# A change to a kernel

A Trainium2 kernel in Tile for eight cores. Each change is traced through the code before it is run; then its result is given, and at the end why.

## The reference

~~~python
import jax, jax.numpy as jnp
from jax import lax
import numpy as np
D_MODEL = 1024
BATCH = 1
SEQ = 1024
DEPTH = 1
CONV_DIM = D_MODEL
CONV_KERNEL = 31
POOL_DIM = D_MODEL
POOL_WINDOWS = (2, 4, 8, 16)
N_POOL_GROUPS = len(POOL_WINDOWS)
POOL_GROUP_DIM = POOL_DIM // N_POOL_GROUPS
POOL_OUT_GROUP_DIM = D_MODEL // N_POOL_GROUPS
D_FF = 2816
FFN_KERNEL = 3
IN_COLS = 2 * CONV_DIM + POOL_DIM + 2 * D_MODEL
EPS = 1e-6
kernel_name = "hybrid_gated_conformer_pool_block"
def rmsnorm(x, g):
    xf = x.astype(jnp.float32)
    y = xf * lax.rsqrt(jnp.mean(xf * xf, axis=-1, keepdims=True) + EPS)
    return (y * g.astype(jnp.float32)).astype(x.dtype)
def layernorm(x, g, b):
    xf = x.astype(jnp.float32)
    mu = jnp.mean(xf, axis=-1, keepdims=True)
    var = jnp.mean(jnp.square(xf - mu), axis=-1, keepdims=True)
    y = (xf - mu) * lax.rsqrt(var + EPS)
    return (y * g.astype(jnp.float32) + b.astype(jnp.float32)).astype(x.dtype)
def causal_dwconv(x, w, b):
    k, c = w.shape
    xp = jnp.pad(x, ((0, 0), (k - 1, 0), (0, 0)))
    y = lax.conv_general_dilated(
        xp, w[:, None, :].astype(x.dtype), window_strides=(1,), padding="VALID",
        dimension_numbers=("NWC", "WIO", "NWC"), feature_group_count=c)
    return y + b
def conformer_conv_branch(val, gate, dw_w, dw_b, ln_g, ln_b, w_out):
    u = val * jax.nn.sigmoid(gate)
    u = causal_dwconv(u, dw_w, dw_b)
    u = layernorm(u, ln_g, ln_b)
    u = jax.nn.silu(u)
    return jnp.einsum("bsc,cd->bsd", u, w_out)
def pool_branch(u, w_groups, scale):
    b, s, _ = u.shape
    uf = u.astype(jnp.float32).reshape(b, s, N_POOL_GROUPS, POOL_GROUP_DIM)
    cs = jnp.cumsum(uf, axis=1)
    pos1 = jnp.arange(1, s + 1, dtype=jnp.float32)[None, :, None]
    outs = []
    for g, w in enumerate(POOL_WINDOWS):
        c = cs[:, :, g]
        lag = jnp.pad(c[:, : s - w], ((0, 0), (w, 0), (0, 0)))
        cnt = jnp.minimum(pos1, float(w))
        outs.append((c - lag) / cnt - uf[:, :, g])
    pooled = jnp.stack(outs, axis=2).astype(u.dtype)
    y = jnp.einsum("bsgc,gcd->bsgd", pooled, w_groups).reshape(b, s, D_MODEL)
    return y * scale
def gdfn(h, w_up, dw_w, dw_b, w_down):
    u = jnp.einsum("bsd,df->bsf", h, w_up)
    u = causal_dwconv(u, dw_w, dw_b)
    a, g = jnp.split(u, 2, axis=-1)
    return jnp.einsum("bsf,fd->bsd", jax.nn.gelu(a) * g, w_down)
def setup_float32(seed: int = 0) -> dict:
    key = jax.random.key(0)
    ks = jax.random.split(key, 20)
    f32 = jnp.float32
    nrm = lambda k, shape: jax.random.normal(k, shape, f32)
    L, D = DEPTH, D_MODEL
    return {
        "x": nrm(ks[0], (BATCH, SEQ, D)),
        "w_in": nrm(ks[1], (L, D, IN_COLS)) * D ** -0.5,
        "b_in": nrm(ks[2], (L, IN_COLS)) * 0.02,
        "conv_dw_w": nrm(ks[3], (L, CONV_KERNEL, CONV_DIM)) * CONV_KERNEL ** -0.5,
        "conv_dw_b": nrm(ks[4], (L, CONV_DIM)) * 0.02,
        "conv_ln_g": 1.0 + 0.05 * nrm(ks[5], (L, CONV_DIM)),
        "conv_ln_b": 0.02 * nrm(ks[6], (L, CONV_DIM)),
        "conv_w_out": nrm(ks[7], (L, CONV_DIM, D)) * CONV_DIM ** -0.5,
        "pool_w": nrm(ks[8], (L, N_POOL_GROUPS, POOL_GROUP_DIM, POOL_OUT_GROUP_DIM)) * POOL_GROUP_DIM ** -0.5,
        "pool_scale": 1.0 + 0.05 * nrm(ks[9], (L, D)),
        "mix_w_out": nrm(ks[10], (L, D, D)) * D ** -0.5,
        "norm_mix": 1.0 + 0.05 * nrm(ks[11], (L, D)),
        "ffn_w_up": nrm(ks[12], (L, D, 2 * D_FF)) * D ** -0.5,
        "ffn_dw_w": nrm(ks[13], (L, FFN_KERNEL, 2 * D_FF)) * FFN_KERNEL ** -0.5,
        "ffn_dw_b": nrm(ks[14], (L, 2 * D_FF)) * 0.02,
        "ffn_w_down": nrm(ks[15], (L, D_FF, D)) * D_FF ** -0.5,
        "norm_ffn": 1.0 + 0.05 * nrm(ks[16], (L, D)),
        "norm_final": 1.0 + 0.05 * nrm(ks[17], (D,)),
    }
def reference_float32(x, w_in, b_in, conv_dw_w, conv_dw_b, conv_ln_g, conv_ln_b, conv_w_out,
              pool_w, pool_scale, mix_w_out, norm_mix, ffn_w_up, ffn_dw_w, ffn_dw_b,
              ffn_w_down, norm_ffn, norm_final):
    c0 = CONV_DIM
    c1 = 2 * CONV_DIM
    c2 = c1 + POOL_DIM
    c3 = c2 + D_MODEL
    for l in range(DEPTH):
        h = rmsnorm(x, norm_mix[l])
        proj = jnp.einsum("bsd,dc->bsc", h, w_in[l]) + b_in[l]
        conv_val, conv_gate = proj[..., :c0], proj[..., c0:c1]
        pool_in = proj[..., c1:c2]
        gate_a = jax.nn.sigmoid(proj[..., c2:c3])
        gate_b = jax.nn.sigmoid(proj[..., c3:])
        ya = conformer_conv_branch(conv_val, conv_gate, conv_dw_w[l], conv_dw_b[l],
                                   conv_ln_g[l], conv_ln_b[l], conv_w_out[l])
        yb = pool_branch(pool_in, pool_w[l], pool_scale[l])
        merged = gate_a * ya + gate_b * yb
        x = x + jnp.einsum("bsd,de->bse", merged, mix_w_out[l])
        h = rmsnorm(x, norm_ffn[l])
        x = x + gdfn(h, ffn_w_up[l], ffn_dw_w[l], ffn_dw_b[l], ffn_w_down[l])
    return rmsnorm(x, norm_final)
_drawn_inputs = setup_float32
def setup_float32(seed=0):
    import zlib
    import numpy as np
    out = dict(_drawn_inputs(seed))
    spreads = {}
    factors = {'b_in': 6.445,
     'conv_dw_b': 4.413,
     'conv_ln_g': 2.858,
     'conv_ln_b': 8.0,
     'ffn_dw_b': 4.066,
     'pool_scale': 3.492,
     'norm_ffn': 2.711}
    for name, (base, spread) in spreads.items():
        noise = np.random.default_rng([zlib.crc32(name.encode()), seed]).standard_normal(out[name].shape)
        drawn = base * np.exp(spread * noise) if base else spread * noise
        out[name] = __import__('jax').numpy.asarray(drawn.astype(out[name].dtype))
    for name, factor in factors.items():
        out[name] = (out[name] * factor).astype(out[name].dtype)
    return out
def setup_inputs():
    return {k: jnp.asarray(v).astype(jnp.bfloat16) for k, v in setup_float32(0).items()}
def reference(**inputs):
    out = reference_float32(**{k: v.astype(jnp.float32) for k, v in inputs.items()})
    return jax.tree.map(lambda v: v.astype(jnp.bfloat16), out)
~~~

## The kernel

This version passes the check below.

~~~python
import concourse.bass as bass
from concourse import mybir
BF = mybir.dt.bfloat16
F32 = mybir.dt.float32
ACT = mybir.ActivationFunctionType
ALU = mybir.AluOpType
ENG = mybir.EngineType
GROUPS = [list(range(8))]
EPS = 1e-6
T = 1024
D = 1024
KW = 31
NS = 36
FS = 352
FB = [(0, 128), (128, 128), (256, 96)]
MESH = ("core_a", "core_b", "hbm")
def input_shard_spec():
    return {
        "x": (None, MESH, None),
        "conv_dw_w": (None, None, MESH),
        "conv_dw_b": (None, MESH),
        "ffn_w_down": (None, MESH, None),
    }
def kernel(tc, ins, outs):
    with (
        tc.sbuf_pool(name="sb", bufs=1) as sb,
        tc.sbuf_pool(name="wk", bufs=2) as wk,
        tc.psum_pool(name="ps", bufs=8) as psp,
        tc.manual_schedule(),
    ):
        _body(tc, tc.nc, ins, outs[0], ins["x"][0], sb, wk, psp)
def _body(tc, nc, ins, out, x, sb, wk, psp):
    def bank(shape, name, dt=F32):
        return psp.tile(shape, dt, tag="ps", name=name)
    epsx = sb.tile([128, 2], F32, name="epsx")
    nc.vector.memset(epsx[:, 0:1], D * EPS)
    nc.vector.memset(epsx[:, 1:2], EPS)
    dum = sb.tile([128, 8], F32, name="dum")
    def preload(func, col, src=None):
        src = epsx[:, 0:1] if src is None else src
        p = src.shape[0]
        nc.scalar.activation(dum[0:p, col:col + 1], src, func, scale=0.0, bias=epsx[0:p, 0:1])
    xo = sb.tile([128, D], BF, name="xo")
    nc.sync.dma_start(out=xo[:], in_=x[:, :])
    va0 = sb.tile([8, 128], BF, name="va0")
    nc.scalar.dma_start(out=va0[:], in_=ins["norm_mix"][0].rearrange("(k p) -> k p", p=128))
    cw = sb.tile([KW, 128], BF, name="cw")
    nc.scalar.dma_start(out=cw[:], in_=ins["conv_dw_w"][0])
    preload(ACT.Sqrt, 0)
    pid_s = nc.sync.partition_id()
    w_in = ins["w_in"][0].rearrange("(k p) n -> p k n", p=128)
    w_own = [sb.tile([128, 8, 128], BF, name=f"wown{j}") for j in range(3)]
    def load_w(j):
        nc.sync.dma_start(out=w_own[j][:], in_=w_in[:, :, bass.ds(pid_s * 128 + j * 1024, 128)])
    load_w(1)
    load_w(0)
    va1 = sb.tile([6, 128], BF, name="va1")
    b3 = ins["b_in"][0, 0:3072].rearrange("(j r p) -> j r p", r=8, p=128)
    b2 = ins["b_in"][0, 3072:5120].rearrange("(r j p) -> r j p", r=8, p=128)
    nc.sync.dma_start(out=va1[0:3, :], in_=b3[:, bass.ds(pid_s, 1), :].rearrange("j o p -> (j o) p"))
    nc.sync.dma_start(out=va1[3:5, :], in_=b2[bass.ds(pid_s, 1), :, :].rearrange("o j p -> (o j) p"))
    nc.sync.dma_start(out=va1[5:6, :], in_=ins["conv_dw_b"][:])
    load_w(2)
    ident = sb.tile([128, 128], BF, name="ident")
    nc.gpsimd.memset(ident[:], 0.0)
    nc.gpsimd.affine_select(
        out=ident[:], in_=ident[:], compare_op=ALU.not_equal, fill=1.0, base=0,
        pattern=[[-1, 128]], channel_multiplier=1,
    )
    ident32 = sb.tile([128, 128], BF, name="ident32")
    nc.vector.tensor_scalar_mul(ident32[:], ident[:], 32.0)
    identf = sb.tile([128, 128], F32, name="identf")
    nc.vector.tensor_copy(identf[:], ident[:])
    onesm = sb.tile([128, 128], BF, name="onesm")
    nc.vector.memset(onesm[:], 1.0 / 1024.0)
    onesf = sb.tile([128, 128], F32, name="onesf")
    nc.vector.memset(onesf[:], 1.0)
    nhalf = sb.tile([128, 2], F32, name="nhalf")
    nc.vector.memset(nhalf[:], -0.5)
    hT = [sb.tile([128, 8, 2, 128], BF, name=f"hT{q}", tag=f"hT{q}") for q in range(4)]
    u_ph = sb.tile([128, 4, 256], BF, name="u_ph")
    u4 = sb.tile([128, 4, 264], BF, name="u4")
    nc.vector.memset(u4[:, :, 0:8], 0.0)
    snd_p = sb.tile([128, 8, 144], BF, name="snd_p")
    snd_u = sb.tile([128, 8, 128], BF, name="snd_u")
    snd_g = sb.tile([128, 8, 2, 128], BF, name="snd_g")
    rcv_p = sb.tile([128, 8, 144], BF, name="rcv_p")
    rcv_u = sb.tile([128, 8, 128], BF, name="rcv_u")
    rcv_g = sb.tile([128, 8, 2, 128], BF, name="rcv_g")
    nc.vector.memset(snd_p[:, 0, 0:16], 0.0)
    et = sb.tile([128, 4, NS, 32], BF, name="et", tag="et")
    va_t = sb.tile([128, 8], F32, name="va_t")
    va_b = sb.tile([128, 6], F32, name="va_b")
    def to_columns(dst, src, n):
        pt = bank([128, 64], "ps_t", BF)
        nc.tensor.transpose(pt[:, 0:n], src[0:n, :], ident[0:n, 0:n])
        nc.vector.tensor_copy(dst[:, 0:n], pt[:, 0:n])
    def norm_send(cc, src, ssum, gcol, hs, dst, sems, nm):
        sr = sb.tile([128, 2], F32, name=f"sr{nm}")
        nc.scalar.activation(sr[:, 0:1], ssum, ACT.Sqrt, bias=epsx[:, 0:1])
        nc.vector.reciprocal(sr[:, 1:2], sr[:, 0:1])
        dt = sb.tile([128, 128], BF, name=f"diag{nm}")
        nc.vector.tensor_scalar_mul(dt[:], ident32[:], sr[:, 1:2])
        pss = []
        for q in range(4):
            ps = bank([128, 2, 128], "ps_x")
            for kk in range(2):
                k = 2 * q + kk
                nc.tensor.matmul(
                    ps[:, kk, :], lhsT=src[:, 128 * k:128 * k + 128], rhs=dt[:], start=True, stop=True
                )
            pss.append(ps)
        for q in range(4):
            nc.vector.tensor_scalar_mul(hs[q][:, 0, :], pss[q][:, 0, :], gcol(2 * q))
            nc.scalar.activation(hs[q][:, 1, :], pss[q][:, 1, :], ACT.Copy, scale=gcol(2 * q + 1))
            cc.remote_dma_broadcast_einops(
                dst[q][:], hs[q][:], remote_sem=sems[q], repeat="R p k t -> S p R k t"
            )
        for q in range(4):
            cc.wait_inc(sems[q], 16, acquire=[dst[q][:]])
    def rhs_h(k, h):
        return hT[k // 2][:, 4 * h:4 * h + 4, k % 2, :]
    def proj(lhs, h, name):
        ps = bank([128, 512], name)
        for k in range(8):
            nc.tensor.matmul(ps[:], lhsT=lhs(k), rhs=rhs_h(k, h), start=(k == 0), stop=(k == 7))
        return ps
    def uout(h, pg, pv):
        sg = wk.tile([128, 512], BF, name="sg", tag="sg")
        nc.scalar.activation(sg[:], pg[:], ACT.Sigmoid, bias=va_b[:, 1:2])
        nc.vector.scalar_tensor_tensor(
            out=u_ph[:, :, 128 * h:128 * h + 128].rearrange("p q m -> p m q"),
            in0=pv[:].rearrange("p (m q) -> p m q", q=4), scalar=va_b[:, 0:1],
            in1=sg[:].rearrange("p (m q) -> p m q", q=4), op0=ALU.add, op1=ALU.mult,
        )
    def build_taps():
        cwr = sb.tile([KW, 4, 4, 32], BF, name="cwr")
        nc.vector.tensor_copy(
            cwr[:], cw[:].rearrange("k (g c) -> k g c", g=4).unsqueeze(2).to_broadcast([KW, 4, 4, 32])
        )
        rev = sb.tile([KW, 39], BF, name="rev")
        nc.gpsimd.memset(rev[:], 0.0)
        nc.gpsimd.affine_select(
            out=rev[:], in_=rev[:], compare_op=ALU.not_equal, fill=1.0, base=-33,
            pattern=[[1, 39]], channel_multiplier=1,
        )
        mk = sb.tile([128, 32], BF, name="mk")
        nc.gpsimd.tensor_tensor(mk[:], ident[:, 0:32], ident[:, 32:64], ALU.add)
        nc.gpsimd.tensor_tensor(mk[:], mk[:], ident[:, 64:96], ALU.add)
        nc.gpsimd.tensor_tensor(mk[:], mk[:], ident[:, 96:128], ALU.add)
        ps = bank([128, 4, 39], "ps_w")
        for g in range(4):
            nc.tensor.matmul(
                ps[:, g, :], lhsT=cwr[:, g, :, :].rearrange("k q c -> k (q c)"), rhs=rev[:],
                start=True, stop=True,
            )
        wt = sb.tile([128, 4, NS], F32, name="wt")
        for q in range(4):
            sl = slice(32 * q, 32 * q + 32)
            nc.vector.tensor_copy(wt[sl, :, :], ps[sl, :, 3 - q:39 - q])
        for g in range(4):
            nc.gpsimd.tensor_tensor(
                et[:, g, :, :], mk[:].unsqueeze(1).to_broadcast([128, NS, 32]),
                wt[:, g, :].unsqueeze(2).to_broadcast([128, NS, 32]), ALU.mult,
            )
        return mk
    def shuffle_in(h):
        ps = bank([128, 4, 128], "ps_si")
        for g in range(4):
            for q in range(4):
                nc.tensor.matmul(
                    ps[32 * q:32 * q + 32, g, :], lhsT=ident[:, 32 * g:32 * g + 32],
                    rhs=u_ph[:, q, 128 * h:128 * h + 128], start=True, stop=True, skip_group_check=True,
                )
        nc.vector.tensor_copy(u4[:, 0:2, 8 + 128 * h:136 + 128 * h], ps[:, 0:2, :])
        nc.scalar.copy(u4[:, 2:4, 8 + 128 * h:136 + 128 * h], ps[:, 2:4, :])
    def conv(h):
        ps = bank([128, 4, 128], "ps_c")
        for g in range(4):
            for j in range(9):
                nc.tensor.matmul(
                    ps[:, g, :], lhsT=et[:, g, 4 * j:4 * j + 4, :].rearrange("p s c -> p (s c)"),
                    rhs=u4[:, g, 8 + 128 * h - j:136 + 128 * h - j], start=(j == 0), stop=(j == 8),
                )
        y4 = wk.tile([128, 4, 128], BF, name="y4", tag="y4")
        nc.vector.tensor_copy(y4[:, 0:2, :], ps[:, 0:2, :])
        nc.scalar.copy(y4[:, 2:4, :], ps[:, 2:4, :])
        return y4
    def shuffle_out(h, y4):
        ps = bank([128, 4, 128], "ps_so")
        for p in range(4):
            for g in range(4):
                nc.tensor.matmul(
                    ps[32 * g:32 * g + 32, p, :], lhsT=ident[:, 32 * p:32 * p + 32],
                    rhs=y4[:, g, :], start=True, stop=True, skip_group_check=True,
                )
        nc.vector.tensor_scalar_add(
            snd_u[:, 4 * h:4 * h + 4, :].rearrange("c s (m p) -> c (s m) p", p=4),
            ps[:].rearrange("c p m -> c m p"), va_b[:, 5:6],
        )
    def pool_corr():
        corr = sb.tile([128, 8, 4, 16], F32, name="corr")
        io = sb.tile([128, 16], F32, name="io")
        nc.gpsimd.iota(io[:], pattern=[[1, 16]], base=1, channel_multiplier=0, allow_small_or_imprecise_dtypes=True)
        nc.gpsimd.memset(corr[:], 1.0)
        for g in range(4):
            w = float(2 << g)
            nc.vector.tensor_scalar(corr[:, 0, g, :], io[:], w, 1.0 / w, op0=ALU.min, op1=ALU.mult)
            nc.vector.reciprocal(corr[:, 0, g, :], corr[:, 0, g, :])
        pid_v = nc.vector.partition_id()
        cor = sb.tile([128, 4, 16], F32, name="cor")
        nc.vector.tensor_copy(cor[:], corr[:, bass.ds(pid_v, 1), :, :].rearrange("p o g t -> p (o g) t"))
        return cor
    def pool_sums():
        sums = []
        prev = rcv_p
        for g in range(4):
            sh = 1 << g
            n = 8 - 2 * g
            lo = 2 * sh - 1
            cur = sb.tile([128, n, 144], F32, name=f"sum{g}", tag=f"sum{g}")
            off = 0 if g == 0 else 2
            nc.gpsimd.tensor_tensor(
                cur[:, :, lo:144], prev[:, off:off + n, lo:144], prev[:, off:off + n, lo - sh:144 - sh], ALU.add
            )
            sums.append(cur)
            prev = cur
        return sums
    def pool_fix(sums):
        for g in range(4):
            nc.gpsimd.tensor_tensor(
                sums[g][:, 0:2, 16:32], sums[g][:, 0:2, 16:32],
                cor[:, g, :].unsqueeze(1).to_broadcast([128, 2, 16]), ALU.mult
            )
    def pool_out(g):
        nc.vector.scalar_tensor_tensor(
            out=pooled[:, 2 * g:2 * g + 2, :], in0=sums[g][:, 0:2, 16:144], scalar=1.0 / (2 << g),
            in1=rcv_p[:, 2 * g:2 * g + 2, 16:144], op0=ALU.mult, op1=ALU.subtract,
        )
    with tc.collective(
        replica_groups=GROUPS, shared_outs=[t[:] for t in hT] + [rcv_p[:], rcv_u[:], rcv_g[:]], sems=7
    ) as cc:
        to_columns(va_t, va0, 8)
        ss = sb.tile([128, 1], F32, name="ss")
        junk = wk.tile([128, D], BF, name="junk", tag="junk")
        nc.scalar.activation(junk[:], xo[:], ACT.Square, accum_out=ss[:])
        hs0 = [sb.tile([128, 2, 128], BF, name=f"hsa{q}", tag=f"hs{q}") for q in range(4)]
        norm_send(cc, xo, ss[:], lambda k: va_t[:, k:k + 1], hs0, hT, cc.sems[0:4], "a")
        to_columns(va_b, va1, 6)
        mk = build_taps()
        cor = pool_corr()
        preload(ACT.Sigmoid, 1, hs0[3][:, 1, 0:1])
        pgv = [[bank([128, 512], "ps_gv") for h in range(2)] for j in range(2)]
        for k in range(8):
            for j in (1, 0):
                for h in range(2):
                    nc.tensor.matmul(
                        pgv[j][h][:], lhsT=w_own[j][:, k, :], rhs=rhs_h(k, h), start=(k == 0), stop=(k == 7)
                    )
        vb = sb.tile([24, 128], BF, name="vb")
        w_gab = sb.tile([128, 8, 256], BF, name="w_gab")
        w_p = sb.tile([128, 4, 2, 256], BF, name="w_p")
        ps_b = sb.tile([128, D], BF, name="ps_b")
        w_u = sb.tile([128, 8, 2, FS], BF, name="w_u")
        w_d = sb.tile([128, 3, D], BF, name="w_d")
        vf = sb.tile([4, 2, FS], BF, name="vf")
        gfr = sb.tile([128, 256], BF, name="gfr")
        nc.vector.tensor_copy(w_gab[0:1, 0, 0:1], hT[3][0:1, 7, 1, 0:1])
        nc.sync.dma_start(out=w_gab[:], in_=w_in[:, :, bass.ds(pid_s * 256 + 3072, 256)])
        for i, n in enumerate(("conv_ln_g", "conv_ln_b", "norm_ffn")):
            nc.sync.dma_start(out=vb[8 * i:8 * i + 8, :], in_=ins[n][0].rearrange("(k p) -> k p", p=128))
        def load_full(t, name, parts):
            v = ins[name][0].rearrange("(k p) n -> p k n", p=128)
            n = 8 // parts
            for h in range(parts):
                nc.sync.dma_start(out=t[:, n * h:n * h + n, :], in_=v[:, n * h:n * h + n, :])
        nc.sync.dma_start(out=w_p[:], in_=ins["pool_w"][0].rearrange("g (k p) n -> p g k n", p=128))
        nc.sync.dma_start(out=ps_b[:], in_=ins["pool_scale"][0:1, :].to_broadcast([128, D]))
        w_o = sb.tile([128, 8, D], BF, name="w_o", tag="w_o")
        load_full(w_o, "conv_w_out", 4)
        w_m = sb.tile([128, 8, D], BF, name="w_m", tag="w_m")
        for j in range(2):
            nc.sync.dma_start(out=vf[0:3, j, :], in_=ins["ffn_dw_w"][0, :, bass.ds(pid_s * FS + 2816 * j, FS)])
            nc.sync.dma_start(out=vf[3:4, j, :], in_=ins["ffn_dw_b"][:, bass.ds(pid_s * FS + 2816 * j, FS)])
        for e in range(4):
            nc.sync.dma_start(
                out=gfr[32 * e:32 * e + 32, :],
                in_=ins["norm_final"][256 * e:256 * e + 256].unsqueeze(0).to_broadcast([32, 256]),
            )
        def load_ffn():
            up_v = ins["ffn_w_up"][0].rearrange("(k p) n -> p k n", p=128)
            for k in range(0, 8, 2):
                for j in range(2):
                    nc.sync.dma_start(
                        out=w_u[:, k:k + 2, j, :], in_=up_v[:, k:k + 2, bass.ds(pid_s * FS + 2816 * j, FS)]
                    )
            wd_v = ins["ffn_w_down"][0]
            nc.sync.dma_start(out=w_d[:, 0:2, :], in_=wd_v[0:256, :].rearrange("(k p) n -> p k n", p=128))
            nc.sync.dma_start(out=w_d[0:96, 2, :], in_=wd_v[256:352, :])
        for h in range(2):
            uout(h, pgv[1][h], pgv[0][h])
        pp0 = proj(lambda k: w_own[2][:, k, :], 0, "ps_p")
        shuffle_in(0)
        nc.scalar.activation(
            snd_p[:, 0:4, 16:144], pp0[:].rearrange("p (s t) -> p s t", s=4), ACT.Identity, bias=va_b[:, 2:3]
        )
        pp1 = proj(lambda k: w_own[2][:, k, :], 1, "ps_p")
        shuffle_in(1)
        nc.scalar.activation(
            snd_p[:, 4:8, 16:144], pp1[:].rearrange("p (s t) -> p s t", s=4), ACT.Identity, bias=va_b[:, 2:3]
        )
        nc.vector.tensor_copy(snd_p[:, 1:8, 0:16], snd_p[:, 0:7, 128:144])
        cc.remote_dma_broadcast_einops(
            rcv_p[:], snd_p[:], remote_sem=cc.sems[4], rearrange="R p S f -> S p R f"
        )
        cc.wait_inc(cc.sems[4], 16, acquire=[rcv_p[:]])
        y0 = conv(0)
        nc.gpsimd.tensor_copy(w_m[0:1, 0, 0:1], rcv_p[0:1, 0, 0:1])
        load_full(w_m, "mix_w_out", 4)
        sums = pool_sums()
        y1 = conv(1)
        def gab(j, h):
            ps = proj(lambda k: w_gab[:, k, 128 * j:128 * j + 128], h, "ps_g")
            nc.scalar.activation(
                snd_g[:, 4 * h:4 * h + 4, j, :], ps[:].rearrange("p (s t) -> p s t", s=4),
                ACT.Sigmoid, bias=va_b[:, 3 + j:4 + j],
            )
        shuffle_out(0, y0)
        shuffle_out(1, y1)
        cc.remote_dma_broadcast_einops(
            rcv_u[:], snd_u[:], remote_sem=cc.sems[5], rearrange="R p S f -> S p R f"
        )
        cc.wait_inc(cc.sems[5], 16, acquire=[rcv_u[:]])
        gab(0, 0)
        nc.vector.tensor_tensor(
            w_p[:], w_p[:],
            ps_b[:].rearrange("p (g n) -> p g n", g=4).unsqueeze(2).to_broadcast([128, 4, 2, 256]), ALU.mult,
        )
        pool_fix(sums)
        vb_t = sb.tile([128, 24], F32, name="vb_t")
        to_columns(vb_t, vb, 24)
        vb_c = sb.tile([128, 24], BF, name="vb_c")
        nc.vector.tensor_copy(vb_c[:], vb_t[:])
        gab(0, 1)
        sq = sb.tile([128, 8, 128], BF, name="sq", tag="sq")
        nc.vector.tensor_tensor(sq[:], rcv_u[:], rcv_u[:], ALU.mult)
        pmean = bank([128, 128], "ps_s")
        pst = bank([128, 2], "ps_s")
        for k in range(8):
            nc.tensor.matmul(
                pst[:, 0:1], lhsT=rcv_u[:, k, :], rhs=onesm[:, 0:1], start=(k == 0), stop=(k == 7)
            )
        for k in range(8):
            nc.tensor.matmul(pmean[:], lhsT=onesm[:], rhs=rcv_u[:, k, :], start=(k == 0), stop=(k == 7))
        for k in range(8):
            nc.tensor.matmul(pst[:, 1:2], lhsT=sq[:, k, :], rhs=onesm[:, 0:1], start=(k == 0), stop=(k == 7))
        st = sb.tile([128, 6], F32, name="st")
        nc.vector.tensor_copy(st[:, 0:2], pst[:])
        nc.vector.tensor_tensor(st[:, 2:3], st[:, 0:1], st[:, 0:1], ALU.mult)
        nc.vector.tensor_tensor(st[:, 3:4], st[:, 1:2], st[:, 2:3], ALU.subtract)
        nc.vector.tensor_scalar(st[:, 3:4], st[:, 3:4], 0.0, EPS, op0=ALU.max, op1=ALU.add)
        nc.gpsimd.tensor_tensor(st[:, 4:5], st[:, 3:4], nhalf[:, 0:1], ALU.pow)
        cen = sb.tile([128, 8, 128], F32, name="cen", tag="f4")
        nc.vector.tensor_tensor(
            cen[:], rcv_u[:], pmean[:].unsqueeze(1).to_broadcast([128, 8, 128]), ALU.subtract
        )
        dln = sb.tile([128, 128], F32, name="dln")
        nc.vector.tensor_scalar_mul(dln[:], identf[:], st[:, 4:5])
        nc.vector.tensor_tensor(
            cen[:], cen[:], vb_c[:, 0:8].unsqueeze(2).to_broadcast([128, 8, 128]), ALU.mult
        )
        gab(1, 0)
        pln = bank([128, 128], "ps_l")
        nc.tensor.matmul(pln[:], lhsT=onesf[:], rhs=dln[:], start=True, stop=True)
        gab(1, 1)
        cc.remote_dma_broadcast_einops(
            rcv_g[:], snd_g[:], remote_sem=cc.sems[6], rearrange="R p S j f -> S p R j f"
        )
        cc.wait_inc(cc.sems[6], 16, acquire=[rcv_g[:]])
    z = sb.tile([128, 8, 128], BF, name="z")
    sz = sb.tile([128, 8, 128], BF, name="sz", tag="sz")
    for h in range(2):
        c = slice(4 * h, 4 * h + 4)
        nc.vector.tensor_tensor(
            z[:, c, :], cen[:, c, :], pln[:].unsqueeze(1).to_broadcast([128, 4, 128]), ALU.mult
        )
        nc.vector.tensor_tensor(
            z[:, c, :], z[:, c, :], vb_c[:, 8 + 4 * h:12 + 4 * h].unsqueeze(2).to_broadcast([128, 4, 128]), ALU.add
        )
        nc.scalar.activation(sz[:, c, :], z[:, c, :], ACT.Sigmoid)
    pooled = sb.tile([128, 8, 128], BF, name="pooled")
    pool_out(0)
    pool_out(1)
    for h in range(2):
        c = slice(4 * h, 4 * h + 4)
        nc.vector.tensor_tensor(z[:, c, :], z[:, c, :], sz[:, c, :], ALU.mult)
    pool_out(2)
    pool_out(3)
    nc.vector.tensor_copy(w_u[0:1, 0, 0, 0:1], rcv_g[0:1, 0, 0, 0:1])
    load_ffn()
    pm = [bank([128, 512], "ps_m") for _ in range(2)]
    for e in range(2):
        nc.tensor.matmul(
            pm[e][:], lhsT=ident[:], rhs=xo[:, 512 * e:512 * e + 512], start=True, stop=False, skip_group_check=True
        )
    gv = rcv_g[:].rearrange("p r j t -> p (r j) t")
    mg = sb.tile([128, 8, 128], BF, name="mg")
    def conv_out(q):
        pa = bank([128, 4, 128], "ps_a")
        for oo in range(4):
            o = 4 * q + oo
            for k in range(8):
                nc.tensor.matmul(
                    pa[:, oo, :], lhsT=w_o[:, k, 128 * o:128 * o + 128], rhs=z[:, k, :],
                    start=(k == 0), stop=(k == 7),
                )
        t1 = wk.tile([128, 4, 128], BF, name="t1", tag="t1")
        nc.vector.tensor_tensor(t1[:], pa[:], gv[:, 4 * q:4 * q + 4, :], ALU.mult)
        return t1
    def pool_mm(q):
        pb = bank([128, 4, 128], "ps_b")
        for oo in range(4):
            o = 4 * q + oo
            g = o // 2
            for k in range(2):
                nc.tensor.matmul(
                    pb[:, oo, :], lhsT=w_p[:, g, k, 128 * (o % 2):128 * (o % 2) + 128],
                    rhs=pooled[:, 2 * g + k, :], start=(k == 0), stop=(k == 1),
                )
        t2 = wk.tile([128, 4, 128], BF, name="t2", tag="t2")
        nc.vector.tensor_tensor(t2[:], pb[:], gv[:, 8 + 4 * q:12 + 4 * q, :], ALU.mult)
        return t2
    t1a = conv_out(0)
    t2a, t2b = pool_mm(0), pool_mm(1)
    nc.vector.tensor_tensor(mg[:, 0:4, :], t1a[:], t2a[:], ALU.add)
    t1b = conv_out(1)
    nc.vector.tensor_tensor(mg[:, 4:8, :], t1b[:], t2b[:], ALU.add)
    preload(ACT.Sqrt, 2, sz[:, 7, 0:1])
    for kh in range(2):
        for e in range(2):
            for k in range(4 * kh, 4 * kh + 4):
                nc.tensor.matmul(
                    pm[e][:], lhsT=mg[:, k, :], rhs=w_m[:, k, 512 * e:512 * e + 512],
                    start=False, stop=(k == 7), skip_group_check=True,
                )
    pt = bank([128, 6, 4], "ps_t", BF)
    vf_t = sb.tile([128, 6, 4], F32, name="vf_t")
    for f in range(3):
        f0, fm = FB[f]
        for j in range(2):
            nc.tensor.transpose(pt[0:fm, 2 * f + j, :], vf[:, j, f0:f0 + fm], ident[0:4, 0:4])
    nc.vector.tensor_copy(vf_t[:, 0:4, :], pt[:, 0:4, :])
    nc.vector.tensor_copy(vf_t[0:96, 4:6, :], pt[0:96, 4:6, :])
    x1 = sb.tile([128, D], F32, name="x1", tag="f4")
    x1r = sb.tile([128, 4, 256], F32, name="x1r")
    x1b = sb.tile([128, D], BF, name="x1b")
    s2 = sb.tile([128, 4], F32, name="s2")
    for e in range(2):
        junk = wk.tile([128, D], BF, name="junk2", tag="junk")
        nc.scalar.activation(junk[:, 0:512], pm[e][:], ACT.Square, accum_out=s2[:, e:e + 1])
        nc.vector.tensor_copy(x1b[:, 512 * e:512 * e + 512], pm[e][:])
    nc.vector.tensor_tensor(s2[:, 2:3], s2[:, 0:1], s2[:, 1:2], ALU.add)
    hg = [sb.tile([128, 8, 2, 128], BF, name=f"hg{q}", tag=f"xg{q}") for q in range(4)]
    hs1 = [sb.tile([128, 2, 128], BF, name=f"hsb{q}", tag=f"hs{q}") for q in range(4)]
    with tc.collective(replica_groups=GROUPS, shared_outs=[t[:] for t in hg], sems=4) as cc:
        norm_send(cc, x1b, s2[:, 2:3], lambda k: vb_t[:, 16 + k:17 + k], hs1, hg, cc.sems, "b")
    preload(ACT.Gelu_apprx_tanh, 3, hs1[3][:, 1, 0:1])
    for e in range(2):
        if e == 0:
            nc.vector.tensor_copy(x1[:, 0:512], pm[0][:])
        else:
            nc.scalar.copy(x1[:, 512:1024], pm[1][:])
    for e in range(4):
        for q in range(4):
            nc.sync.dma_start(
                out=x1r[32 * e:32 * e + 32, q, :], in_=x1[32 * q:32 * q + 32, 256 * e:256 * e + 256]
            )
    act = sb.tile([128, 3, 8, 8, 16], BF, name="act", tag="et")
    ub6 = sb.tile([128, 6, 2 + T], BF, name="ub6", tag="w_o")
    ub = [[ub6[:, 3 * j + f, :] for f in range(3)] for j in range(2)]
    for j in range(2):
        for f in range(3):
            nc.gpsimd.memset(ub[j][f][:, 0:2], 0.0)
    def up_mm(ps, j, f, h, k):
        f0, fm = FB[f]
        nc.tensor.matmul(
            ps[0:fm, :], lhsT=w_u[:, k, j, f0:f0 + fm], rhs=hg[k // 2][:, 4 * h:4 * h + 4, k % 2, :],
            start=(k == 0), stop=(k == 7),
        )
    def conv3(ps, j, f, h):
        fm = FB[f][1]
        t0 = 512 * h
        col = lambda q: vf_t[0:fm, 2 * f + j, q:q + 1]
        b = ub[j][f]
        nc.scalar.copy(b[0:fm, 2 + t0:514 + t0], ps[0:fm, :])
        y = wk.tile([128, 512], F32, name="y", tag="y", bufs=3)
        nc.scalar.activation(y[0:fm, :], ps[0:fm, :], ACT.Identity, scale=col(2), bias=col(3))
        nc.vector.scalar_tensor_tensor(
            out=y[0:fm, :], in0=b[0:fm, 1 + t0:513 + t0], scalar=col(1), in1=y[0:fm, :],
            op0=ALU.mult, op1=ALU.add,
        )
        yb = wk.tile([128, 512], BF, name="yb", tag="yb", bufs=4)
        nc.vector.scalar_tensor_tensor(
            out=yb[0:fm, :], in0=b[0:fm, t0:512 + t0], scalar=col(0), in1=y[0:fm, :],
            op0=ALU.mult, op1=ALU.add,
        )
        return yb
    order = [(j, f, h) for f in range(3) for h in range(2) for j in range(2)]
    first = order[:4]
    done = {}
    pss = {g: bank([128, 512], "ps_u") for g in first}
    for k in range(8):
        for g in first:
            up_mm(pss[g], *g, k)
    def finish(f, h):
        fm = FB[f][1]
        ya, yg = done[(0, f, h)], done[(1, f, h)]
        ge = wk.tile([128, 512], BF, name="ge", tag="ge")
        nc.scalar.activation(ge[0:fm, :], ya[0:fm, :], ACT.Gelu_apprx_tanh)
        nc.vector.tensor_tensor(
            act[0:fm, f, :, 4 * h:4 * h + 4, :].rearrange("p m s i -> p s m i"),
            ge[0:fm, :].rearrange("p (s m i) -> p s m i", s=4, i=16),
            yg[0:fm, :].rearrange("p (s m i) -> p s m i", s=4, i=16), ALU.mult,
        )
    late = None
    for g in order:
        if g not in pss:
            pss[g] = bank([128, 512], "ps_u")
            for k in range(8):
                up_mm(pss[g], *g, k)
        done[g] = conv3(pss[g], *g)
        if g[0] == 0 and late is not None:
            finish(*late)
        if g[0] == 1:
            late = g[1:]
    finish(*late)
    preload(ACT.Sqrt, 4, act[0:96, 2, 7, 7, 0:1])
    sel = sb.tile([128, 48], BF, name="sel")
    nc.gpsimd.memset(sel[:], 0.0)
    blk = sb.tile([128, 4, 32], F32, name="blk")
    mk32 = sb.tile([128, 32], F32, name="mk32")
    nc.vector.tensor_copy(mk32[:], mk[:])
    nc.vector.tensor_copy(blk[:], mk32[:].unsqueeze(1).to_broadcast([128, 4, 32]))
    nc.vector.tensor_tensor(sel[:, 16:32], mk[:, 0:16], mk[:, 16:32], ALU.add)
    got = [sb.tile([128, 2, D], BF, name=f"got{m}", tag=f"xg{m}") for m in range(4)]
    fin = sb.tile([128, 4, 8, 256], BF, name="fin", tag="w_m")
    s3 = sb.tile([128, 4, 4], F32, name="s3")
    out_v = out[0].rearrange("(R q r) (e f) -> q e r R f", q=4, r=32, e=4)
    part = [sb.tile([128, 2, D], BF, name=f"part{m}", tag=f"hT{m}") for m in range(4)]
    with tc.collective(
        replica_groups=GROUPS, shared_outs=[g[:] for g in got] + [fin[:]], sems=8
    ) as cc:
        pd = {}
        def down(m, e, fs):
            if (m, e) not in pd:
                pd[m, e] = bank([128, 512], "ps_d")
            for f in fs:
                fm = FB[f][1]
                nc.tensor.matmul(
                    pd[m, e][:], lhsT=act[0:fm, f, m, :, :].rearrange("p s i -> p (s i)"),
                    rhs=w_d[0:fm, f, 512 * e:512 * e + 512], start=(f == 0), stop=(f == 2),
                )
        def push(m):
            q = m // 2
            nc.vector.tensor_copy(part[q][:, m % 2, 0:512], pd[m, 0][:])
            nc.scalar.copy(part[q][:, m % 2, 512:1024], pd[m, 1][:])
            cc.remote_dma_broadcast_einops(
                got[q][:, m % 2, :], part[q][:, m % 2, :], remote_sem=cc.sems[q],
                rearrange="R (S j) e -> S (R j) e",
            )
            if m % 2 == 1:
                cc.wait_inc(cc.sems[q], 32, acquire=[got[q][:]])
        def last(q):
            pz = bank([128, 256], "ps_z")
            for e in range(4):
                sl = slice(32 * e, 32 * e + 32)
                c = slice(256 * e, 256 * e + 256)
                nc.tensor.matmul(
                    pz[sl, :], lhsT=sel[:, 16:48], rhs=got[q][:, 0, c], start=True, stop=False,
                    skip_group_check=True,
                )
                nc.tensor.matmul(
                    pz[sl, :], lhsT=sel[:, 0:32], rhs=got[q][:, 1, c], start=False, stop=True,
                    skip_group_check=True,
                )
            x2 = wk.tile([128, 256], F32, name="x2", tag="x2")
            nc.vector.tensor_tensor(x2[:], pz[:], x1r[:, q, :], ALU.add)
            junk = wk.tile([128, 256], BF, name="junk3", tag="junk3")
            nc.scalar.activation(junk[:], x2[:], ACT.Square, accum_out=s3[:, q, 0:1])
            pn = bank([128, 1], "ps_n")
            nc.tensor.matmul(
                pn[:], lhsT=blk[:].rearrange("p a b -> p (a b)"), rhs=s3[:, q, 0:1], start=True, stop=True
            )
            nc.scalar.activation(s3[:, q, 1:2], pn[:], ACT.Sqrt, scale=1.0 / D, bias=epsx[:, 1:2])
            nc.vector.reciprocal(s3[:, q, 2:3], s3[:, q, 1:2])
            yo = wk.tile([128, 256], BF, name="yo", tag="yo")
            nc.vector.scalar_tensor_tensor(
                out=yo[:], in0=x2[:], scalar=s3[:, q, 2:3], in1=gfr[:], op0=ALU.mult, op1=ALU.mult
            )
            cc.remote_dma_broadcast_einops(
                fin[:, q, :, :], yo[:], remote_sem=cc.sems[4 + q], repeat="R p e -> S p R e"
            )
            cc.wait_inc(cc.sems[4 + q], 16, acquire=[fin[:, q, :, :]])
            for e in range(4):
                nc.sync.dma_start(out=out_v[q, e], in_=fin[32 * e:32 * e + 32, q, :, :])
        for m in range(3):
            for e in range(2):
                down(m, e, (0, 1))
        for m in range(8):
            for e in range(2):
                down(m, e, (0, 1, 2) if m >= 3 else (2,))
            push(m)
            if m >= 4 and m % 2 == 0:
                last(m // 2 - 2)
        last(2)
        last(3)
~~~

## The check

Each version is built for the chip and then run in the instruction-level simulator with its race detector on. The run must end, and the outputs must be finite and agree with the reference within bounds. A version can fail by a data race, a semaphore race, a deadlock, NaN or inf, wrong values, a read of memory that it has not written, or a refusal by the build. The simulator fills memory that was never written with NaN and refuses most reads of bytes that still belong to an earlier tile. Tile gives a tile its slot at its first write; tiles of one tag take their slots in the order in which the code first writes them, while other ready work may be reordered; a deadlock over slots is found when the kernel is built.

## Change 1, to the kernel above

~~~diff
--- before.py
+++ after.py
@@ -60,7 +60,6 @@
     nc.sync.dma_start(out=va1[0:3, :], in_=b3[:, bass.ds(pid_s, 1), :].rearrange("j o p -> (j o) p"))
     nc.sync.dma_start(out=va1[3:5, :], in_=b2[bass.ds(pid_s, 1), :, :].rearrange("o j p -> (o j) p"))
     nc.sync.dma_start(out=va1[5:6, :], in_=ins["conv_dw_b"][:])
-    load_w(2)
     ident = sb.tile([128, 128], BF, name="ident")
     nc.gpsimd.memset(ident[:], 0.0)
     nc.gpsimd.affine_select(
@@ -77,6 +76,17 @@
     nc.vector.memset(onesf[:], 1.0)
     nhalf = sb.tile([128, 2], F32, name="nhalf")
     nc.vector.memset(nhalf[:], -0.5)
+    corr = sb.tile([128, 8, 4, 16], F32, name="corr")
+    io = sb.tile([128, 16], F32, name="io")
+    nc.gpsimd.iota(io[:], pattern=[[1, 16]], base=1, channel_multiplier=0, allow_small_or_imprecise_dtypes=True)
+    nc.vector.memset(corr[:], 1.0)
+    for g in range(4):
+        w = float(2 << g)
+        nc.vector.tensor_scalar(corr[:, 0, g, :], io[:], w, 1.0 / w, op0=ALU.min, op1=ALU.mult)
+    nc.vector.reciprocal(corr[:, 0, :, :], corr[:, 0, :, :])
+    pid_v = nc.vector.partition_id()
+    cor = sb.tile([128, 4, 16], F32, name="cor")
+    nc.vector.tensor_copy(cor[:], corr[:, bass.ds(pid_v, 1), :, :].rearrange("p o g t -> p (o g) t"))
     hT = [sb.tile([128, 8, 2, 128], BF, name=f"hT{q}", tag=f"hT{q}") for q in range(4)]
     u_ph = sb.tile([128, 4, 256], BF, name="u_ph")
     u4 = sb.tile([128, 4, 264], BF, name="u4")
@@ -95,9 +105,9 @@
         pt = bank([128, 64], "ps_t", BF)
         nc.tensor.transpose(pt[:, 0:n], src[0:n, :], ident[0:n, 0:n])
         nc.vector.tensor_copy(dst[:, 0:n], pt[:, 0:n])
-    def norm_send(cc, src, ssum, gcol, hs, dst, sems, nm):
+    def norm_send(cc, src, ssum, rest, gcol, hs, dst, sems, nm):
         sr = sb.tile([128, 2], F32, name=f"sr{nm}")
-        nc.scalar.activation(sr[:, 0:1], ssum, ACT.Sqrt, bias=epsx[:, 0:1])
+        nc.scalar.activation(sr[:, 0:1], ssum, ACT.Sqrt, bias=rest)
         nc.vector.reciprocal(sr[:, 1:2], sr[:, 0:1])
         dt = sb.tile([128, 128], BF, name=f"diag{nm}")
         nc.vector.tensor_scalar_mul(dt[:], ident32[:], sr[:, 1:2])
@@ -198,35 +208,19 @@
             snd_u[:, 4 * h:4 * h + 4, :].rearrange("c s (m p) -> c (s m) p", p=4),
             ps[:].rearrange("c p m -> c m p"), va_b[:, 5:6],
         )
-    def pool_corr():
-        corr = sb.tile([128, 8, 4, 16], F32, name="corr")
-        io = sb.tile([128, 16], F32, name="io")
-        nc.gpsimd.iota(io[:], pattern=[[1, 16]], base=1, channel_multiplier=0, allow_small_or_imprecise_dtypes=True)
-        nc.gpsimd.memset(corr[:], 1.0)
-        for g in range(4):
-            w = float(2 << g)
-            nc.vector.tensor_scalar(corr[:, 0, g, :], io[:], w, 1.0 / w, op0=ALU.min, op1=ALU.mult)
-            nc.vector.reciprocal(corr[:, 0, g, :], corr[:, 0, g, :])
-        pid_v = nc.vector.partition_id()
-        cor = sb.tile([128, 4, 16], F32, name="cor")
-        nc.vector.tensor_copy(cor[:], corr[:, bass.ds(pid_v, 1), :, :].rearrange("p o g t -> p (o g) t"))
-        return cor
-    def pool_sums():
-        sums = []
-        prev = rcv_p
-        for g in range(4):
-            sh = 1 << g
-            n = 8 - 2 * g
-            lo = 2 * sh - 1
-            cur = sb.tile([128, n, 144], F32, name=f"sum{g}", tag=f"sum{g}")
-            off = 0 if g == 0 else 2
-            nc.gpsimd.tensor_tensor(
-                cur[:, :, lo:144], prev[:, off:off + n, lo:144], prev[:, off:off + n, lo - sh:144 - sh], ALU.add
-            )
-            sums.append(cur)
-            prev = cur
-        return sums
-    def pool_fix(sums):
+    sums = []
+    def pool_sum(g):
+        prev = sums[g - 1] if g else rcv_p
+        sh = 1 << g
+        n = 8 - 2 * g
+        lo = 2 * sh - 1
+        cur = sb.tile([128, n, 144], F32, name=f"sum{g}", tag=f"sum{g}")
+        off = 0 if g == 0 else 2
+        nc.gpsimd.tensor_tensor(
+            cur[:, :, lo:144], prev[:, off:off + n, lo:144], prev[:, off:off + n, lo - sh:144 - sh], ALU.add
+        )
+        sums.append(cur)
+    def pool_fix():
         for g in range(4):
             nc.gpsimd.tensor_tensor(
                 sums[g][:, 0:2, 16:32], sums[g][:, 0:2, 16:32],
@@ -245,10 +239,9 @@
         junk = wk.tile([128, D], BF, name="junk", tag="junk")
         nc.scalar.activation(junk[:], xo[:], ACT.Square, accum_out=ss[:])
         hs0 = [sb.tile([128, 2, 128], BF, name=f"hsa{q}", tag=f"hs{q}") for q in range(4)]
-        norm_send(cc, xo, ss[:], lambda k: va_t[:, k:k + 1], hs0, hT, cc.sems[0:4], "a")
+        norm_send(cc, xo, ss[:], epsx[:, 0:1], lambda k: va_t[:, k:k + 1], hs0, hT, cc.sems[0:4], "a")
         to_columns(va_b, va1, 6)
         mk = build_taps()
-        cor = pool_corr()
         preload(ACT.Sigmoid, 1, hs0[3][:, 1, 0:1])
         pgv = [[bank([128, 512], "ps_gv") for h in range(2)] for j in range(2)]
         for k in range(8):
@@ -265,20 +258,22 @@
         w_d = sb.tile([128, 3, D], BF, name="w_d")
         vf = sb.tile([4, 2, FS], BF, name="vf")
         gfr = sb.tile([128, 256], BF, name="gfr")
-        nc.vector.tensor_copy(w_gab[0:1, 0, 0:1], hT[3][0:1, 7, 1, 0:1])
+        nc.vector.tensor_copy(w_own[2][0:1, 0, 0:1], hT[3][0:1, 7, 1, 0:1])
+        load_w(2)
         nc.sync.dma_start(out=w_gab[:], in_=w_in[:, :, bass.ds(pid_s * 256 + 3072, 256)])
         for i, n in enumerate(("conv_ln_g", "conv_ln_b", "norm_ffn")):
             nc.sync.dma_start(out=vb[8 * i:8 * i + 8, :], in_=ins[n][0].rearrange("(k p) -> k p", p=128))
-        def load_full(t, name, parts):
+        def load_full(t, name, parts, which):
             v = ins[name][0].rearrange("(k p) n -> p k n", p=128)
             n = 8 // parts
-            for h in range(parts):
+            for h in which:
                 nc.sync.dma_start(out=t[:, n * h:n * h + n, :], in_=v[:, n * h:n * h + n, :])
         nc.sync.dma_start(out=w_p[:], in_=ins["pool_w"][0].rearrange("g (k p) n -> p g k n", p=128))
         nc.sync.dma_start(out=ps_b[:], in_=ins["pool_scale"][0:1, :].to_broadcast([128, D]))
         w_o = sb.tile([128, 8, D], BF, name="w_o", tag="w_o")
-        load_full(w_o, "conv_w_out", 4)
+        load_full(w_o, "conv_w_out", 4, range(4))
         w_m = sb.tile([128, 8, D], BF, name="w_m", tag="w_m")
+        load_full(w_m, "mix_w_out", 4, (0, 1))
         for j in range(2):
             nc.sync.dma_start(out=vf[0:3, j, :], in_=ins["ffn_dw_w"][0, :, bass.ds(pid_s * FS + 2816 * j, FS)])
             nc.sync.dma_start(out=vf[3:4, j, :], in_=ins["ffn_dw_b"][:, bass.ds(pid_s * FS + 2816 * j, FS)])
@@ -315,9 +310,6 @@
         )
         cc.wait_inc(cc.sems[4], 16, acquire=[rcv_p[:]])
         y0 = conv(0)
-        nc.gpsimd.tensor_copy(w_m[0:1, 0, 0:1], rcv_p[0:1, 0, 0:1])
-        load_full(w_m, "mix_w_out", 4)
-        sums = pool_sums()
         y1 = conv(1)
         def gab(j, h):
             ps = proj(lambda k: w_gab[:, k, 128 * j:128 * j + 128], h, "ps_g")
@@ -331,19 +323,30 @@
             rcv_u[:], snd_u[:], remote_sem=cc.sems[5], rearrange="R p S f -> S p R f"
         )
         cc.wait_inc(cc.sems[5], 16, acquire=[rcv_u[:]])
+        pool_sum(0)
+        pool_sum(1)
         gab(0, 0)
         nc.vector.tensor_tensor(
             w_p[:], w_p[:],
             ps_b[:].rearrange("p (g n) -> p g n", g=4).unsqueeze(2).to_broadcast([128, 4, 2, 256]), ALU.mult,
         )
-        pool_fix(sums)
         vb_t = sb.tile([128, 24], F32, name="vb_t")
         to_columns(vb_t, vb, 24)
         vb_c = sb.tile([128, 24], BF, name="vb_c")
         nc.vector.tensor_copy(vb_c[:], vb_t[:])
         gab(0, 1)
+        pt = bank([128, 6, 4], "ps_t", BF)
+        vf_t = sb.tile([128, 6, 4], F32, name="vf_t")
+        for f in range(3):
+            f0, fm = FB[f]
+            for j in range(2):
+                nc.tensor.transpose(pt[0:fm, 2 * f + j, :], vf[:, j, f0:f0 + fm], ident[0:4, 0:4])
+        nc.vector.tensor_copy(vf_t[:, 0:4, :], pt[:, 0:4, :])
+        nc.vector.tensor_copy(vf_t[0:96, 4:6, :], pt[0:96, 4:6, :])
         sq = sb.tile([128, 8, 128], BF, name="sq", tag="sq")
         nc.vector.tensor_tensor(sq[:], rcv_u[:], rcv_u[:], ALU.mult)
+        nc.vector.tensor_copy(w_m[0:1, 4, 0:1], rcv_u[0:1, 0, 0:1])
+        load_full(w_m, "mix_w_out", 4, (2, 3))
         pmean = bank([128, 128], "ps_s")
         pst = bank([128, 2], "ps_s")
         for k in range(8):
@@ -360,7 +363,10 @@
         nc.vector.tensor_tensor(st[:, 3:4], st[:, 1:2], st[:, 2:3], ALU.subtract)
         nc.vector.tensor_scalar(st[:, 3:4], st[:, 3:4], 0.0, EPS, op0=ALU.max, op1=ALU.add)
         nc.gpsimd.tensor_tensor(st[:, 4:5], st[:, 3:4], nhalf[:, 0:1], ALU.pow)
-        cen = sb.tile([128, 8, 128], F32, name="cen", tag="f4")
+        pool_sum(2)
+        pool_sum(3)
+        pool_fix()
+        cen = sb.tile([128, 8, 128], BF, name="cen")
         nc.vector.tensor_tensor(
             cen[:], rcv_u[:], pmean[:].unsqueeze(1).to_broadcast([128, 8, 128]), ALU.subtract
         )
@@ -388,14 +394,12 @@
             z[:, c, :], z[:, c, :], vb_c[:, 8 + 4 * h:12 + 4 * h].unsqueeze(2).to_broadcast([128, 4, 128]), ALU.add
         )
         nc.scalar.activation(sz[:, c, :], z[:, c, :], ACT.Sigmoid)
-    pooled = sb.tile([128, 8, 128], BF, name="pooled")
-    pool_out(0)
-    pool_out(1)
     for h in range(2):
         c = slice(4 * h, 4 * h + 4)
         nc.vector.tensor_tensor(z[:, c, :], z[:, c, :], sz[:, c, :], ALU.mult)
-    pool_out(2)
-    pool_out(3)
+    pooled = sb.tile([128, 8, 128], BF, name="pooled")
+    for g in range(4):
+        pool_out(g)
     nc.vector.tensor_copy(w_u[0:1, 0, 0, 0:1], rcv_g[0:1, 0, 0, 0:1])
     load_ffn()
     pm = [bank([128, 512], "ps_m") for _ in range(2)]
@@ -405,17 +409,18 @@
         )
     gv = rcv_g[:].rearrange("p r j t -> p (r j) t")
     mg = sb.tile([128, 8, 128], BF, name="mg")
-    def conv_out(q):
-        pa = bank([128, 4, 128], "ps_a")
+    pa = [bank([128, 4, 128], "ps_a") for _ in range(2)]
+    def conv_out(q, kh):
         for oo in range(4):
             o = 4 * q + oo
-            for k in range(8):
-                nc.tensor.matmul(
-                    pa[:, oo, :], lhsT=w_o[:, k, 128 * o:128 * o + 128], rhs=z[:, k, :],
-                    start=(k == 0), stop=(k == 7),
-                )
+            for k in range(4 * kh, 4 * kh + 4):
+                nc.tensor.matmul(
+                    pa[q][:, oo, :], lhsT=w_o[:, k, 128 * o:128 * o + 128], rhs=z[:, k, :],
+                    start=(k == 0 and oo == 0), stop=(k == 7), skip_group_check=True,
+                )
+    def gate_a(q):
         t1 = wk.tile([128, 4, 128], BF, name="t1", tag="t1")
-        nc.vector.tensor_tensor(t1[:], pa[:], gv[:, 4 * q:4 * q + 4, :], ALU.mult)
+        nc.vector.tensor_tensor(t1[:], pa[q][:], gv[:, 4 * q:4 * q + 4, :], ALU.mult)
         return t1
     def pool_mm(q):
         pb = bank([128, 4, 128], "ps_b")
@@ -430,10 +435,14 @@
         t2 = wk.tile([128, 4, 128], BF, name="t2", tag="t2")
         nc.vector.tensor_tensor(t2[:], pb[:], gv[:, 8 + 4 * q:12 + 4 * q, :], ALU.mult)
         return t2
-    t1a = conv_out(0)
+    conv_out(0, 0)
+    conv_out(1, 0)
+    conv_out(0, 1)
+    t1a = gate_a(0)
     t2a, t2b = pool_mm(0), pool_mm(1)
     nc.vector.tensor_tensor(mg[:, 0:4, :], t1a[:], t2a[:], ALU.add)
-    t1b = conv_out(1)
+    conv_out(1, 1)
+    t1b = gate_a(1)
     nc.vector.tensor_tensor(mg[:, 4:8, :], t1b[:], t2b[:], ALU.add)
     preload(ACT.Sqrt, 2, sz[:, 7, 0:1])
     for kh in range(2):
@@ -443,14 +452,6 @@
                     pm[e][:], lhsT=mg[:, k, :], rhs=w_m[:, k, 512 * e:512 * e + 512],
                     start=False, stop=(k == 7), skip_group_check=True,
                 )
-    pt = bank([128, 6, 4], "ps_t", BF)
-    vf_t = sb.tile([128, 6, 4], F32, name="vf_t")
-    for f in range(3):
-        f0, fm = FB[f]
-        for j in range(2):
-            nc.tensor.transpose(pt[0:fm, 2 * f + j, :], vf[:, j, f0:f0 + fm], ident[0:4, 0:4])
-    nc.vector.tensor_copy(vf_t[:, 0:4, :], pt[:, 0:4, :])
-    nc.vector.tensor_copy(vf_t[0:96, 4:6, :], pt[0:96, 4:6, :])
     x1 = sb.tile([128, D], F32, name="x1", tag="f4")
     x1r = sb.tile([128, 4, 256], F32, name="x1r")
     x1b = sb.tile([128, D], BF, name="x1b")
@@ -459,11 +460,12 @@
         junk = wk.tile([128, D], BF, name="junk2", tag="junk")
         nc.scalar.activation(junk[:, 0:512], pm[e][:], ACT.Square, accum_out=s2[:, e:e + 1])
         nc.vector.tensor_copy(x1b[:, 512 * e:512 * e + 512], pm[e][:])
-    nc.vector.tensor_tensor(s2[:, 2:3], s2[:, 0:1], s2[:, 1:2], ALU.add)
+        if e == 0:
+            nc.vector.tensor_scalar_add(s2[:, 2:3], s2[:, 0:1], D * EPS)
     hg = [sb.tile([128, 8, 2, 128], BF, name=f"hg{q}", tag=f"xg{q}") for q in range(4)]
     hs1 = [sb.tile([128, 2, 128], BF, name=f"hsb{q}", tag=f"hs{q}") for q in range(4)]
     with tc.collective(replica_groups=GROUPS, shared_outs=[t[:] for t in hg], sems=4) as cc:
-        norm_send(cc, x1b, s2[:, 2:3], lambda k: vb_t[:, 16 + k:17 + k], hs1, hg, cc.sems, "b")
+        norm_send(cc, x1b, s2[:, 1:2], s2[:, 2:3], lambda k: vb_t[:, 16 + k:17 + k], hs1, hg, cc.sems, "b")
     preload(ACT.Gelu_apprx_tanh, 3, hs1[3][:, 1, 0:1])
     for e in range(2):
         if e == 0:
~~~

### Trace

1. The hunks, in order.
 - `load_w(2)` leaves the preamble.
 - The `corr/io/cor` build moves to the preamble. The memset goes to `nc.vector`, and one reciprocal covers `corr[:, 0, :, :]`.
 - `norm_send` gains `rest`, used as the Sqrt bias.
 - `pool_sums()` becomes `pool_sum(g)` over a body-level list `sums`; `pool_fix()` loses its argument.
 - The dummy write moves from `w_gab` to `w_own[2]`, followed by `load_w(2)`.
 - `load_full` gains `which`; `w_m` loads as (0, 1) early and (2, 3) after a dummy write from `rcv_u`.
 - The gpsimd dummy copy from `rcv_p` goes away; pool sums are placed later.
 - The `vf` transposes move up into the first collective (tag `ps`).
 - `cen` becomes BF under its own tag.
 - `pool_out` calls are regrouped.
 - `conv_out` is split in k halves over two open `pa` banks, with `start=(k == 0 and oo == 0)`.
 - `s2[:, 2:3]` becomes `s2[:, 0:1]` plus `D * EPS`.

2. `load_w(2)`: is `w_own[2]` filled before `pp0 = proj(lambda k: w_own[2][:, k, :], 0, ...)`? `nc.vector.tensor_copy(w_own[2][0:1, 0, 0:1], hT[3][0:1, 7, 1, 0:1])` writes one element, then the DMA overwrites the whole tile, and `proj` comes later in the code. The index 7, 1, 0 lies inside `[128, 8, 2, 128]`. The source was acquired by `cc.wait_inc(sems[q], 16, acquire=[dst[q][:]])` with q=3. The sync queue now stalls until hT[3] lands. Earlier on that queue are only xo, w_own[1], w_own[0] and va1, which the exchange needs or does not touch. Nothing producing hT stands behind the stall, so there is no cycle. `w_gab` now has only its DMA as writer, covering the tile.

3. `corr`: does the new order keep the values? iota gives 1..16 and the memset gives 1.0 everywhere. For g=0, w=2: min(1,2)/2 = 0.5, reciprocal 2, then 1s. For g=3, w=16: t/16, reciprocal 16/t. The one reciprocal follows all four `tensor_scalar` writes on rows g=0..3, so it covers exactly what the four separate ones did. Core 0 selects row 0, others read ones. The Vector read of `io` crosses from gpsimd, and Tile orders it through the tile. `cor` is a body name before `pool_fix` runs. The VectorE memset is legal on SBUF. Values unchanged.

4. `norm_send`: the first call has `rest = epsx[:, 0:1]`, which is D*EPS, as before. The second computes sqrt(s2[1] + (s2[0] + D*EPS)). `s2[:, 2:3]` is written in trip e=0, after the Square that writes `s2[:, 0:1]`, and before the Sqrt. `s2[:, 1:2]` is written in trip e=1 on ScalarE. Is a same-engine read of an accumulator output by the next ACTIVATE safe? The Trainium skill's VectorE page warns of a stale ScalarE accumulator read without a semaphore, when it feeds the next op's `scale` operand. Here `ssum` is a tile read of tracked bytes, and Tile issues the semaphores for such a read-after-write. The first `norm_send` has the same form, `ss` from `accum_out` straight into Sqrt. Bias is a [128,1] F32 pointer, a legal operand.

5. `pool_sum`: g=0 has n=8, lo=1, reading `rcv_p[:, 0:8, 1:144]` and `0:143`. g=1 has n=6, lo=3, reading sum0 rows 2:8, columns 3:144 and 1:142; sum0 is written from column 1. g=2 has n=4, lo=7, columns 7 and 3 of sum1, written from 3. g=3 has n=2, lo=15, columns 15 and 7 of sum2, written from 7. No unwritten column is read. `pool_fix` runs after all four sums and alters rows 0:2, while the next sum reads rows from 2, so either order is the same. Calls 0, 1, 2, 3 keep `sums[g - 1]` valid. The `rcv_p` read follows `cc.wait_inc(cc.sems[4], 16, acquire=[rcv_p[:]])`.

6. gpsimd queue: could `pow` block pool sums in a cycle? `pow` waits on `st`, which depends on PE statistics of `rcv_u`, whose exchange precedes it. None needs sums 2 and 3, whose only consumer after `pool_fix` is `pool_out`, past the collective. No cycle.

7. `w_m`: parts h=0, 1 write rows 0:4; h=2, 3 write rows 4:8. The dummy sits at row 4 and is overwritten by h=2. All eight rows are written, before the `mg` matmuls in code order. The Vector dummy waits on `rcv_u`, already read by `sq` just above it. The removed `rcv_p` copy only delayed DMAs; the acquire for `rcv_p` stays in `wait_inc`.

8. `vf_t`: are `vf` bytes loaded at the new place? The four `vf` DMAs stand earlier in the text, rows 0:3 and 3:4 for j=0, 1. Transposes write 4 bf16 at byte offset 8*(2f+j), aligned and even, so each element lands at its address under the PSUM page's 2-byte rule. `pt` rows 96:128 of slots 4, 5 are neither written nor read. `conv3` uses `0:fm`.

9. `cen` BF: operands are `rcv_u` with one PSUM input `pmean`; later `cen` with one PSUM input `pln`. One PSUM operand each, legal. Rounding is two bf16 steps in a value that ends as bf16 `z`; noise of about 0.4% does not look like a failure. Space: `x1` alone keeps tag `f4`, so growth is 2048 bytes. Sum of `sb`: 178818, of `wk`: 28672, together 207490 bytes before padding. The limit is about 208 KiB = 212992. Padding to 32 bytes adds some hundreds. It fits.

10. `pa`: each is 4*128*4 = 2048 bytes, one bank. Trip q=0, kh=0, oo=0, k=0 has start and clears the bits of the whole bank over all four quadrants. oo=0, k=1..3 add. oo=1, k=0 has no start: its columns 128:256 have clear bits, so it overwrites, then k=1..3 add. oo=3 ends likewise. `conv_out(1, 0)` starts in the other bank. `conv_out(0, 1)` runs k=4..7 with no start, so all four groups add onto set bits. Had `start=(k == 0)` remained, oo=1 would have cleared oo=0's bits and lost half the sum; the written condition avoids this. The PSUM page gives exactly this idiom: first_mm only on the first matmul issued in the bank, with disjoint columns. Matmuls run in program order on PE.

11. Slots: eight banks in tag `ps`. First writes run pm0, pm1, pa0, pa1, pb0, pb1: six live, and pln was last read by `z` earlier. pa0, pb0, pb1, pa1 are read by DVE before the four `ps_x`; pm0 and pm1 stay until the `x1` copies. That is 2 + 4, within 8. Does strict rotation apply? In the old order pm0, pm1, pa, pb, pb, pa, pt, then four `ps_x`, rotation would have put the second `ps_x` on pm0, which is still read after `norm_send`. The passing build therefore takes any free slot, and the new order asks for one tile fewer there. In the first collective, `pt` is read at once by two copies.

12. `pooled` is created before its four writers; `pool_out`'s closure finds `pooled` and `sums`. `t1` and `t2` keep two buffers each with two uses. DVE order gate_a(0), t2a, t2b, add, gate_a(1), add matches PE order with conv_out(1, 1) last, so there is no cycle.

13. No step left a fault standing. The riskiest new access is the startless matmul into `pa[q][:, 1:4, :]`; it closes on `start=(k == 0 and oo == 0)`, issued first in its bank. Residual doubt lies with bf16 `cen` and the space margin of about 5 KB. The forecast is a pass.

Verdict before the run: it passes the check (chance of passing: 88 in 100).

### Result

The version passed the check.

## Why change 1 passed

A near version gave wrong values:

~~~text
AssertionError: relative error 3.994514e-01 > 2e-2
assert 0.3994514332125826 < 0.02
~~~

From that version to this one:

~~~diff
--- before.py
+++ after.py
@@ -417,5 +417,5 @@
                 nc.tensor.matmul(
                     pa[q][:, oo, :], lhsT=w_o[:, k, 128 * o:128 * o + 128], rhs=z[:, k, :],
-                    start=(k == 0), stop=(k == 7), skip_group_check=True,
+                    start=(k == 0 and oo == 0), stop=(k == 7), skip_group_check=True,
                 )
     def gate_a(q):
~~~

The split `conv_out` breaks most easily because two k halves of four column groups share one bank. `pa[q]` is `[128, 4, 128]` in F32: 2048 bytes, exactly one bank. `conv_out(0, 0)` leaves all four `oo` groups open until `conv_out(0, 1)` resumes them.

The PSUM page gives the rule: a first matmul with the start flag clears the written-bits of the whole bank over the quadrants it writes. A later matmul without that flag then adds where a bit is set and overwrites where it is clear. With `start=(k == 0 and oo == 0)` there is one clear per bank. The k=0 matmuls of `oo` 1, 2 and 3 overwrite onto clear bits, and k=4..7 add.

With `start=(k == 0)` the k=0 matmul of `oo`=3 comes last and leaves the bits of `oo` 0, 1 and 2 clear. Their k=4 matmul then overwrites the k=0..3 sum, so three of four groups lose half their terms, in both banks. The message, relative error 3.994514e-01 against 2e-2, fits: finite but wrong. It names no buffer; the two versions differ only in that line.

The earlier kernel also used `start=(k == 0)`, but ran k=0..7 of one `oo` before the next, so every cleared group was already complete.

On a chip. No chip run of this version is shown, and a pass in the simulator leaves that open.

The trace in hindsight. The forecast was right. Step 10 decided it: it ran the flags by hand and predicted the near version's loss, "oo=1 would have cleared oo=0's bits". Recounted, 4*128*4 = 2048 bytes, one bank. Step 9's sums hold: 178818 + 28672 = 207490, against about 208 KiB. Pool column starts 1, 3, 7, 15 hold too. Step 11 rested partly on an inference about slot choice, "takes any free slot"; the pass shows that these tiles fit. The pass settles, for these inputs, both doubts left in step 13: bf16 `cen` and space.

To carry over. When a contraction is split so that several column groups in one PSUM bank, over the same quadrants, stay open together, check that no matmul but the first issued there carries the start flag and that the groups' columns are disjoint.
